# Attention stage: rescheduling of the cache loads, key/value norms and turns, residual carry, and the later query half's sum of squares and RoPE

A Trainium2 kernel in Tile, reviewed for correctness before it was run.

## The reference

~~~python
import math
import jax, jax.numpy as jnp
from jax import lax
import numpy as np
D_MODEL = 1024
BATCH = 1
SEQ = 128
DEPTH = 2
DEC_BATCH = 1
DEC_SEQ = 512
PAST_LEN = 256
GRID_W = 64
N_MIXERS = 2
N_HYENA_LAYERS = (DEPTH + 1) // 2
N_ATTN_LAYERS = DEPTH // 2
N_HEADS = 8
N_KV_HEADS = 2
HEAD_DIM = 128
QKV_DIM = (N_HEADS + 2 * N_KV_HEADS) * HEAD_DIM
Q_BLOCK = 128
ROPE_THETA = 10000.0
QK_EPS = 1e-6
HYENA_ORDER = 2
POS_EMB_DIM = 33
FILTER_WIDTH = 64
N_INNER_MLPS = 2
FAST_DECAY_PCT = 0.3
SLOW_DECAY_PCT = 1.5
DECAY_TARGET = 1e-2
MOD_SHIFT = 0.0
D_FF = 2816
LN_EPS = 1e-5
N_MOD = 6
DN_ALPHA = (2 * DEPTH) ** 0.25
DN_BETA = (8 * DEPTH) ** -0.25
kernel_name = 'hybrid_hyena_gqa_diffusion_step'
F32 = jnp.float32
def _layer_norm(x, g, b):
    xf = x.astype(F32)
    mu = jnp.mean(xf, -1, keepdims=True)
    var = jnp.mean(jnp.square(xf - mu), -1, keepdims=True)
    return ((xf - mu) * lax.rsqrt(var + LN_EPS) * g + b).astype(x.dtype)
def _rms_norm(x, g):
    xf = x.astype(F32)
    return (xf * lax.rsqrt(jnp.mean(jnp.square(xf), -1, keepdims=True) + QK_EPS) * g).astype(x.dtype)
def _dwconv3(x, w, b):
    L = x.shape[1]
    xp = jnp.pad(x, ((0, 0), (1, 1), (0, 0)))
    return xp[:, :L] * w[0] + xp[:, 1:L + 1] * w[1] + xp[:, 2:L + 2] * w[2] + b
def _modulation(cond, w_mod, b_mod):
    m = jax.nn.silu(cond) @ w_mod + b_mod
    return m.reshape(cond.shape[0], 1, N_MOD, D_MODEL)
def _hyena_filters(L, w1, b1, w2, b2, w_out, freq):
    t = jnp.linspace(0.0, 1.0, L, dtype=F32)[:, None]
    n_bands = (POS_EMB_DIM - 1) // 2
    w = 2.0 * math.pi * jnp.arange(L, dtype=F32) / L
    f = jnp.linspace(1e-4, n_bands - 1, n_bands, dtype=F32)
    ang = w[:, None] * f[None, :]
    z = jnp.concatenate([t, jnp.cos(ang), -jnp.sin(ang)], -1)
    h = jnp.sin(freq * (z @ w1 + b1))
    for i in range(N_INNER_MLPS):
        h = jnp.sin(freq * (h @ w2[i] + b2[i]))
    k = (h @ w_out).astype(F32).reshape(L, 2, D_MODEL)
    max_decay = math.log(DECAY_TARGET) / FAST_DECAY_PCT
    min_decay = math.log(DECAY_TARGET) / SLOW_DECAY_PCT
    deltas = jnp.abs(jnp.linspace(min_decay, max_decay, D_MODEL, dtype=F32))
    decay = jnp.exp(-t * deltas)
    return k * (decay + MOD_SHIFT)[:, None, :]
def _bidir_fftconv(u, k, bias):
    L = u.shape[1]
    k_full = jnp.concatenate([k[:, 0], jnp.zeros((1, D_MODEL), F32), k[:0:-1, 1]], 0)
    uf = u.astype(F32)
    y = jnp.fft.irfft(jnp.fft.rfft(uf, n=2 * L, axis=1) * jnp.fft.rfft(k_full, axis=0)[None],
                      n=2 * L, axis=1)[:, :L]
    return (y + uf * bias.astype(F32)).astype(u.dtype)
def _hyena_mixer(h, in_w, in_b, short_w, short_b, pw1, pb1, pw2, pb2, pwout, freq, filt_bias, out_w, out_b):
    L = h.shape[1]
    z = _dwconv3(h @ in_w + in_b, short_w, short_b)
    x0, x1, v = jnp.split(z, HYENA_ORDER + 1, axis=-1)
    k = _hyena_filters(L, pw1, pb1, pw2, pb2, pwout, freq)
    v = _bidir_fftconv(v * x1, k, filt_bias)
    return (x0 * v) @ out_w + out_b
def _qkv_heads(h, w_qkv, b_qkv, q_gain, k_gain):
    B, L, _ = h.shape
    z = h @ w_qkv + b_qkv
    q, k, v = jnp.split(z, [N_HEADS * HEAD_DIM, (N_HEADS + N_KV_HEADS) * HEAD_DIM], axis=-1)
    q = _rms_norm(q.reshape(B, L, N_HEADS, HEAD_DIM), q_gain)
    k = _rms_norm(k.reshape(B, L, N_KV_HEADS, HEAD_DIM), k_gain)
    return q, k, v.reshape(B, L, N_KV_HEADS, HEAD_DIM)
def _axial_rope_tables(L):
    n_rows = L // GRID_W
    rows = jnp.repeat(jnp.arange(n_rows), GRID_W).astype(F32)
    cols = jnp.tile(jnp.arange(GRID_W), n_rows).astype(F32)
    half = HEAD_DIM // 2
    inv = ROPE_THETA ** (-jnp.arange(0, half, 2, dtype=F32) / half)
    ang = jnp.concatenate([rows[:, None] * inv, cols[:, None] * inv], -1)
    return jnp.cos(ang), jnp.sin(ang)
def _apply_rope(x, cos, sin):
    xf = x.astype(F32).reshape(x.shape[:-1] + (HEAD_DIM // 2, 2))
    x1, x2 = xf[..., 0], xf[..., 1]
    c = cos[None, :, None, :]
    s = sin[None, :, None, :]
    return jnp.stack([x1 * c - x2 * s, x1 * s + x2 * c], -1).reshape(x.shape).astype(x.dtype)
def _blocked_gqa(q, k, v):
    B, Lq = q.shape[:2]
    G = N_HEADS // N_KV_HEADS
    nb = Lq // Q_BLOCK
    qb = q.reshape(B, nb, Q_BLOCK, N_KV_HEADS, G, HEAD_DIM).transpose(1, 0, 2, 3, 4, 5)
    kf = k.astype(F32)
    vf = v.astype(F32)
    scale = HEAD_DIM ** -0.5
    def one_block(qblk):
        s = jnp.einsum('bqkgd,bskd->bkgqs', qblk.astype(F32), kf) * scale
        p = jax.nn.softmax(s, axis=-1)
        return jnp.einsum('bkgqs,bskd->bqkgd', p, vf).astype(q.dtype)
    o = lax.map(one_block, qb)
    return o.transpose(1, 0, 2, 3, 4, 5).reshape(B, Lq, N_HEADS * HEAD_DIM)
def _attn_context(h, w_qkv, b_qkv, q_gain, k_gain, w_o, b_o):
    q, k, v = _qkv_heads(h, w_qkv, b_qkv, q_gain, k_gain)
    return _blocked_gqa(q, k, v) @ w_o + b_o, k, v
def _attn_latent(h, k_ctx, v_ctx, w_qkv, b_qkv, q_gain, k_gain, w_o, b_o):
    q, k, v = _qkv_heads(h, w_qkv, b_qkv, q_gain, k_gain)
    cos, sin = _axial_rope_tables(h.shape[1])
    q = _apply_rope(q, cos, sin)
    k = _apply_rope(k, cos, sin)
    k_all = jnp.concatenate([k, k_ctx.astype(k.dtype)], axis=1)
    v_all = jnp.concatenate([v, v_ctx.astype(v.dtype)], axis=1)
    return _blocked_gqa(q, k_all, v_all) @ w_o + b_o
def _conv_ffn(h, w_in, b_in, conv_w, conv_b, w_out, b_out):
    u = _dwconv3(h @ w_in + b_in, conv_w, conv_b)
    g, val = jnp.split(u, 2, axis=-1)
    return (jax.nn.gelu(g) * val) @ w_out + b_out
def _trunk(x, cond, P, cache_k=None, cache_v=None):
    is_ctx = cache_k is None
    new_k, new_v = [], []
    for l in range(DEPTH):
        mods = _modulation(cond, P['w_mod'][l], P['b_mod'][l])
        j = l // N_MIXERS
        h = x * (1.0 + mods[:, :, 1]) + mods[:, :, 0]
        if l % N_MIXERS == 0:
            out = _hyena_mixer(h, P['hy_in_w'][j], P['hy_in_b'][j], P['hy_short_w'][j], P['hy_short_b'][j],
                               P['hy_pos_w1'][j], P['hy_pos_b1'][j], P['hy_pos_w2'][j], P['hy_pos_b2'][j],
                               P['hy_pos_wout'][j], P['hy_freq'][j], P['hy_filt_bias'][j],
                               P['hy_out_w'][j], P['hy_out_b'][j])
        elif is_ctx:
            out, k, v = _attn_context(h, P['at_qkv_w'][j], P['at_qkv_b'][j], P['at_q_gain'][j],
                                      P['at_k_gain'][j], P['at_o_w'][j], P['at_o_b'][j])
            new_k.append(k)
            new_v.append(v)
        else:
            out = _attn_latent(h, cache_k[:, j], cache_v[:, j], P['at_qkv_w'][j], P['at_qkv_b'][j],
                               P['at_q_gain'][j], P['at_k_gain'][j], P['at_o_w'][j], P['at_o_b'][j])
        x = _layer_norm(DN_ALPHA * x + (1.0 + mods[:, :, 2]) * out, P['ln_g'][l, 0], P['ln_b'][l, 0])
        h = x * (1.0 + mods[:, :, 4]) + mods[:, :, 3]
        out = _conv_ffn(h, P['ff_in_w'][l], P['ff_in_b'][l], P['ff_conv_w'][l], P['ff_conv_b'][l],
                        P['ff_out_w'][l], P['ff_out_b'][l])
        x = _layer_norm(DN_ALPHA * x + (1.0 + mods[:, :, 5]) * out, P['ln_g'][l, 1], P['ln_b'][l, 1])
    if is_ctx:
        return x, jnp.stack(new_k, axis=1), jnp.stack(new_v, axis=1)
    return x
def setup_inputs(seed: int = 0) -> dict:
    key = jax.random.key(seed)
    ks = iter(jax.random.split(key, 48))
    def nrm(shape, std):
        return std * jax.random.normal(next(ks), shape, F32)
    D = D_MODEL
    NH, NA = N_HYENA_LAYERS, N_ATTN_LAYERS
    qk_w = nrm((NA, D, (N_HEADS + N_KV_HEADS) * HEAD_DIM), D ** -0.5)
    v_w = nrm((NA, D, N_KV_HEADS * HEAD_DIM), DN_BETA * D ** -0.5)
    return {
        'x_prompt': nrm((BATCH, SEQ, D), 1.0),
        'x_sample': nrm((DEC_BATCH, DEC_SEQ, D), 1.0),
        'cache_k': nrm((DEC_BATCH, NA, PAST_LEN, N_KV_HEADS, HEAD_DIM), 1.0),
        'cache_v': nrm((DEC_BATCH, NA, PAST_LEN, N_KV_HEADS, HEAD_DIM), 0.5),
        'c': nrm((DEC_BATCH, D), 1.0),
        'c_ctx': nrm((D,), 1.0),
        'w_mod': nrm((DEPTH, D, N_MOD * D), 0.2 * D ** -0.5),
        'b_mod': nrm((DEPTH, N_MOD * D), 0.01),
        'ln_g': 1.0 + nrm((DEPTH, 2, D), 0.01),
        'ln_b': nrm((DEPTH, 2, D), 0.01),
        'hy_in_w': nrm((NH, D, (HYENA_ORDER + 1) * D), D ** -0.5),
        'hy_in_b': nrm((NH, (HYENA_ORDER + 1) * D), 0.01),
        'hy_short_w': nrm((NH, 3, (HYENA_ORDER + 1) * D), 3 ** -0.5),
        'hy_short_b': nrm((NH, (HYENA_ORDER + 1) * D), 0.01),
        'hy_pos_w1': nrm((NH, POS_EMB_DIM, FILTER_WIDTH), POS_EMB_DIM ** -0.5),
        'hy_pos_b1': nrm((NH, FILTER_WIDTH), 0.01),
        'hy_pos_w2': nrm((NH, N_INNER_MLPS, FILTER_WIDTH, FILTER_WIDTH), FILTER_WIDTH ** -0.5),
        'hy_pos_b2': nrm((NH, N_INNER_MLPS, FILTER_WIDTH), 0.01),
        'hy_pos_wout': nrm((NH, FILTER_WIDTH, 2 * (HYENA_ORDER - 1) * D), 0.1 * FILTER_WIDTH ** -0.5),
        'hy_freq': 1.0 + nrm((NH, FILTER_WIDTH), 0.01),
        'hy_filt_bias': nrm((NH, D), 0.1),
        'hy_out_w': nrm((NH, D, D), DN_BETA * D ** -0.5),
        'hy_out_b': nrm((NH, D), 0.01),
        'at_qkv_w': jnp.concatenate([qk_w, v_w], axis=-1),
        'at_qkv_b': nrm((NA, QKV_DIM), 0.01),
        'at_q_gain': 1.0 + nrm((NA, HEAD_DIM), 0.01),
        'at_k_gain': 1.0 + nrm((NA, HEAD_DIM), 0.01),
        'at_o_w': nrm((NA, N_HEADS * HEAD_DIM, D), DN_BETA * (N_HEADS * HEAD_DIM) ** -0.5),
        'at_o_b': nrm((NA, D), 0.01),
        'ff_in_w': nrm((DEPTH, D, 2 * D_FF), DN_BETA * D ** -0.5),
        'ff_in_b': nrm((DEPTH, 2 * D_FF), 0.01),
        'ff_conv_w': nrm((DEPTH, 3, 2 * D_FF), 3 ** -0.5),
        'ff_conv_b': nrm((DEPTH, 2 * D_FF), 0.01),
        'ff_out_w': nrm((DEPTH, D_FF, D), DN_BETA * D_FF ** -0.5),
        'ff_out_b': nrm((DEPTH, D), 0.01),
    }
def reference(x_prompt, x_sample, cache_k, cache_v, c, c_ctx, w_mod, b_mod, ln_g, ln_b,
              hy_in_w, hy_in_b, hy_short_w, hy_short_b, hy_pos_w1, hy_pos_b1, hy_pos_w2, hy_pos_b2,
              hy_pos_wout, hy_freq, hy_filt_bias, hy_out_w, hy_out_b,
              at_qkv_w, at_qkv_b, at_q_gain, at_k_gain, at_o_w, at_o_b,
              ff_in_w, ff_in_b, ff_conv_w, ff_conv_b, ff_out_w, ff_out_b):
    P = {
        'w_mod': w_mod, 'b_mod': b_mod, 'ln_g': ln_g, 'ln_b': ln_b,
        'hy_in_w': hy_in_w, 'hy_in_b': hy_in_b, 'hy_short_w': hy_short_w, 'hy_short_b': hy_short_b,
        'hy_pos_w1': hy_pos_w1, 'hy_pos_b1': hy_pos_b1, 'hy_pos_w2': hy_pos_w2, 'hy_pos_b2': hy_pos_b2,
        'hy_pos_wout': hy_pos_wout, 'hy_freq': hy_freq, 'hy_filt_bias': hy_filt_bias,
        'hy_out_w': hy_out_w, 'hy_out_b': hy_out_b,
        'at_qkv_w': at_qkv_w, 'at_qkv_b': at_qkv_b, 'at_q_gain': at_q_gain, 'at_k_gain': at_k_gain,
        'at_o_w': at_o_w, 'at_o_b': at_o_b,
        'ff_in_w': ff_in_w, 'ff_in_b': ff_in_b, 'ff_conv_w': ff_conv_w, 'ff_conv_b': ff_conv_b,
        'ff_out_w': ff_out_w, 'ff_out_b': ff_out_b,
    }
    y_prompt, new_cache_k, new_cache_v = _trunk(x_prompt, c_ctx[None, :], P)
    y_sample = _trunk(x_sample, c, P, cache_k, cache_v)
    return (y_prompt, y_sample, new_cache_k, new_cache_v)
_drawn_inputs = setup_inputs
def setup_inputs(seed=0):
    import zlib
    import numpy as np
    out = dict(_drawn_inputs(seed))
    spreads = {}
    factors = {'cache_k': 8.0,
     'cache_v': 8.0,
     'b_mod': 3.965,
     'ln_g': 2.888,
     'ln_b': 2.8,
     'hy_in_b': 8.0,
     'hy_short_b': 8.0,
     'hy_pos_b1': 8.0,
     'hy_pos_b2': 8.0,
     'hy_freq': 8.0,
     'hy_out_b': 7.876,
     'at_qkv_b': 2.773,
     'at_q_gain': 22.278,
     'at_k_gain': 97.138,
     'at_o_b': 23.835,
     'ff_in_b': 8.0,
     'ff_conv_b': 8.0,
     'ff_out_b': 5.592}
    for name, (base, spread) in spreads.items():
        noise = np.random.default_rng([zlib.crc32(name.encode()), seed]).standard_normal(out[name].shape)
        drawn = base * np.exp(spread * noise) if base else spread * noise
        out[name] = __import__('jax').numpy.asarray(drawn.astype(out[name].dtype))
    for name, factor in factors.items():
        out[name] = (out[name] * factor).astype(out[name].dtype)
    return out
~~~

## The kernel before

This version passed the check below.

Parts that the change does not touch are left out, as marked.

~~~python
import math
from contextlib import ExitStack
import numpy as np
import concourse.bacc as bacc
import concourse.bass as bass
import concourse.tile as tile
from concourse import bass_utils, mybir
from concourse.masks import make_identity
F32 = mybir.dt.float32
F32R = mybir.dt.float32r
I32 = mybir.dt.int32
AF = mybir.ActivationFunctionType
ALU = mybir.AluOpType
AX = mybir.AxisListType
P = 128
D = 1024
KD = D // P
L = 512
LC = 128
NT = L + LC
FF = 2816
KF = FF // P
WC = 644
WO = 642
C0 = 514
ALPHA = 4.0 ** 0.25
SCALE = 128.0 ** -0.5
TWO_PI = 2.0 * math.pi
MAGIC = 1.5 * 2.0 ** 23
TURN = float(np.nextafter(np.float32(TWO_PI), np.float32(0.0)))
LAT3 = (0, 1, 2)
REST = (3, 4)
ALL5 = (0, 1, 2, 3, 4)
def shape_constants():
# ... lines 35 to 68 left out
    cols = np.tile(np.arange(64), L // 64).astype(f4)
# ... lines 70 to 77 left out
COLS = {}
# ... lines 79 to 124 left out
class Parts:
    def __init__(self, pool, name, kt, m, n, offs, spare=None):
        self.spare = spare
        self.pool, self.name, self.m, self.n, self.offs = pool, name, m, n, offs
        self.tiles = [pool.tile([P, m, n], F32, tag=f"{name}{i}", name=f"{name}{i}") for i in range(kt // m)]
# ... lines 130 to 140 left out
    def rest(self, b, k):
        src, n = self.part(k, 2, REST)
        c = k // self.m
        if k % self.m == 0:
            tag = f"{self.name}{c - 1}" if c else f"{self.name}s"
            self.split = (self.spare[0] if self.spare is not None and not c else self.pool).tile([P, 2, self.m, n], F32R, tag=tag, name=f"{self.name}r{c}")
        o = k % self.m
        th, tl = (self.split[:, j, o:o + 2] for j in range(2))
        b.split(src, th, tl)
        return {k + j: self.views(th[:, j], tl[:, j], REST) for j in range(2)}
class Keep:
    def __init__(self, h, groups, acts):
        self.h, self.groups, self.acts = h, groups, acts
    def whl(self, g, wk, n):
        if g not in self.groups:
            return None
        s = self.groups.index(g)
        return [t().rearrange("p k t -> p (k t)")[:, s * 1024:(s + 1) * 1024].rearrange("p (m n) -> p m n", m=wk)
                for t in (lambda: self.h()[2], lambda: self.h()[3])]
    def act(self, k):
        if k not in self.acts:
            return None
        s = self.acts.index(k)
        return [self.h()[i][:, s:s + 1] for i in (0, 1)]
class TokenPass:
    def __init__(self, b, act, kt, w, nn, toks, lo_eng, before=None, tail=0, keep=None, rest=None, ahead=1, lag=2):
# ... lines 167 to 173 left out
        if before:
            self.order = None
        self.next = 0
    def weights(self, k):
        b, g = self.b, k // self.wk
        if g not in self.ws:
            r = k // self.rk
            if r not in self.raws:
                m = min(self.rk, self.kt - r * self.rk)
                raw = b.raw([P, m, self.nn * 512])
                b.nc.sync.dma_start(out=raw, in_=self.w[:, r * self.rk:r * self.rk + m, :])
                self.raws = {r: raw}
            m = min(self.wk, self.kt - g * self.wk)
            kept = self.keep and self.keep.whl(g, self.wk, self.nn * 512)
            if kept:
                self.ws[g] = kept
# ... lines 190 to 195 left out
    def begin(self):
        p = self.before
        kept = p.keep.groups if p.keep else []
        self.ws = {g: p.ws[g] for g in p.ring + kept}
        gs = p.ring + [g for g in range((self.kt + self.wk - 1) // self.wk) if g not in self.ws] + kept
        self.order = [k for g in gs for k in range(g * self.wk, min((g + 1) * self.wk, self.kt))]
    def prep(self, j):
        if self.order is None:
            self.begin()
        while self.next <= min(j, self.kt - 1):
            k = self.order[self.next]
            self.parts[k] = [self.weights(k)]
            if self.before and self.before.rest:
                self.parts[k].append(self.before.rests[k])
            else:
                kept = self.keep and self.keep.act(k)
                self.parts[k] += self.act(k, 1, self.toks, *(kept or ()))
            self.next += 1
            while self.rest and (self.due + self.lag <= k or self.next == self.kt) and self.due < self.kt:
                self.rests.update(self.rest(self.due))
                self.due += 2
    def run(self, done, hooks, follow=None, early=None):
        b, kt, nn = self.b, self.kt, self.nn
        ahead = self.ahead
# ... lines 220 to 227 left out
        for j in range(kt - self.tail):
            self.prep(j + ahead)
            if follow and j + ahead >= kt:
                follow.prep(j + ahead - kt)
            for f in hooks.get(j, ()):
                f()
            for i in self.toks:
                product(j, i)
        self.prep(kt - 1)
        if follow:
            follow.prep(1)
        if early:
            early()
        for t, i in enumerate(self.toks):
            for f in hooks.get(f"t{t}", ()):
                f()
            for j in range(kt - self.tail, kt):
                product(j, i)
            done(i, [outs[i, n] for n in range(nn)])
class Build:
    def __init__(self, ctx, tc, io):
# ... lines 249 to 254 left out
        self.dram = ctx.enter_context(tc.tile_pool(name="dram", bufs=1, space=bass.MemoryType.DRAM))
# ... lines 256 to 258 left out
    def pool(self, stack, name, side=None, bufs=1, space=None):
        kw = {"space": space} if space else {}
        return stack.enter_context(self.tc.tile_pool(name=name, bufs=bufs, side=side, reuse_waits="tile", **kw))
    def open_psum(self):
        self.psum_stack = ExitStack()
        self.p1 = self.pool(self.psum_stack, "p1", bufs=8, space=bass.MemoryType.PSUM)
    def ps1(self):
        return self.p1.tile([P, 512], F32, tag="p1", name=self.uid("p1"))
    def raw(self, shape):
        return self.wp.tile(shape, F32, tag="raw", name=self.uid("raw"), bufs=3)
    def whl(self, shape):
        return self.wp.tile(shape, F32R, tag="whl", name=self.uid("whl"), bufs=6)
    def small(self, shape, dt=F32):
        return self.sp.tile(shape, dt, tag="small", name=self.uid("small"), bufs=5)
    def act_tile(self, shape, dt=F32R):
        return self.sp.tile(shape, dt, tag="act", name=self.uid("act"), bufs=4)
    def tiny(self, shape, tag):
        return self.cst.tile(shape, F32, tag=tag, name=self.uid(tag), bufs=1 if shape[1] > 4 else 2)
    def split(self, full, hi, lo, lo_eng=None):
        self.nc.scalar.copy(out=hi, in_=full)
        (lo_eng or self.nc.vector).tensor_tensor(out=lo, in0=full, in1=hi.bitcast(F32), op=ALU.subtract)
    def mm3(self, out, sh, sl, mh, ml, start, stop):
        mm = self.nc.tensor.matmul
        mm(out, lhsT=sh, rhs=mh, start=start, stop=False)
        mm(out, lhsT=sh, rhs=ml, start=False, stop=False)
        mm(out, lhsT=sl, rhs=mh, start=False, stop=stop)
    def vec(self, name):
        a, b = COLS[name]
        return self.cols[:, a:b]
    def setup(self):
        nc, io, cst = self.nc, self.io, self.cst
        self.cols = cst.tile([P, io["cols"].shape[1]], F32, name="cols")
        nc.sync.dma_start(out=self.cols, in_=io["cols"])
        self.ident = cst.tile([P, P], F32, name="ident")
        make_identity(nc, self.ident)
        self.condT = cst.tile([P, KD, 32], F32, name="condT")
        nc.gpsimd.memset(self.condT, 0.0)
        a = COLS["c"][0]
        nc.scalar.activation(self.condT[:, :, 0:2], self.cols[:, a:a + 16].rearrange("p (i k) -> p k i", i=2), AF.Silu)
        for l in range(2):
            t = self.vec(f"bm{l}")
            nc.gpsimd.tensor_scalar_add(t[:, 8:24], t[:, 8:24], 1.0)
            nc.gpsimd.tensor_scalar_add(t[:, 32:48], t[:, 32:48], 1.0)
        self.turns = cst.tile([P, 1], F32, name="turns")
        nc.vector.tensor_scalar_mul(self.turns, self.vec("freq"), 1.0 / TWO_PI)
        self.modsT = [cst.tile([P, 2, 48], F32, name=f"modsT{l}") for l in range(2)]
        self.zs = []
        for i in range(3):
            t = self.sp.tile([P, WC], F32, name=f"zs{i}")
# ... lines 308 to 321 left out
    def mods_units(self, l, rounds, apart=True):
        nc = self.nc
        for r in rounds:
            ps = None
            for k in range(KD):
                if ps is None:
                    ps = self.ps1()
                raw = self.raw([P, 2048])
# ... lines 330 to 349 left out
    def to_dram_rows(self, vecs, n, name):
# ... lines 351 to 355 left out
        d = self.dram.tile([n, D], F32, name=name)
        nc.sync.dma_start(out=d.rearrange("n (k p) -> (n k) p", p=P), in_=sb)
        return d
    def derive(self, l):
        nc = self.nc
        v = self.cst.tile([P, 9, 8], F32, tag="derv", name=f"derv{l}", bufs=1)
        tmp = self.cst.tile([P, 8], F32, tag="dtmp", name=f"dtmp{l}", bufs=1)
# ... lines 363 to 376 left out
    def derive_next(self):
        nc = self.nc
        v = self.cst.tile([P, 3, 8], F32, name="dervn")
        tmp = self.cst.tile([P, 8], F32, tag="dtmp", name="dtmpn", bufs=1)
# ... lines 381 to 387 left out
    def h_scalars(self, g, b, l, shift, scale, name):
        nc = self.nc
        a = self.cst.tile([P, 2, 8], F32, name=name + "a")
        s = self.cst.tile([P, 2, 8], F32, name=name + "b")
# ... lines 392 to 396 left out
    def bcast(self, pool, dram_row, bufs=3):
        t = pool.tile([P, D], F32, tag="bc", name=self.uid("bc"), bufs=bufs)
        self.nc.sync.dma_start(out=t, in_=dram_row.broadcast_to([P, D]))
        return t
    def open_h(self, stack, ffn=None):
        hp = self.pool(stack, self.uid("hp"), side="right")
        if ffn is not None:
            self.fv = hp.tile([P, 220], F32, name=f"fv{ffn}")
            self.nc.sync.dma_start(out=self.fv, in_=self.io["fv"][ffn])
        return tuple(hp.tile([P, KD, n], F32R, name=self.uid(s)) for s, n in (("hhA", 384), ("hlA", 384), ("hhB", 256), ("hlB", 256)))
# ... lines 407 to 488 left out
    def fm_tile(self, raw, half, h):
        ws = self.fm_weights(raw, half)
        return self.fm_chunk(ws, h[0], h[1], 384), self.fm_chunk(ws, h[2], h[3], 256)
    def fm_tiles(self, parts, h, pending, ws=None):
        a = []
        ws = ws or [self.fm_weights(*p) for p in parts]
# ... lines 495 to 533 left out
    def out_projection(self, passes, xs, gates, finish, hooks=None, final=None, early=None, mid=None, after=None, at=None):
        nc, whole = self.nc, len(passes) == 2
        def done(i, ps, n0=0, between=None):
            g = gates()[1 if i == 4 else 0]
            ts = []
# ... lines 539 to 545 left out
            for t, cs in ts:
                nc.vector.tensor_tensor(out=xs[i][:, cs], in0=xs[i][:, cs], in1=t, op=ALU.add)
        def last(i, ps):
            done(i, ps, 0 if whole else 1, mid if i == 4 else None)
            if final:
# ... lines 551 to 561 left out
        return [lambda i=i: finish(i, xs[i]) for i in REST]
    def carry(self, xs, d, eng, tile, single=False):
        for r, op, part in ((0, ALU.mult, xs), (1, ALU.add, xs[:4]), (2, ALU.add, xs[4:])):
            t = tile([P, D])
# ... lines 566 to 587 left out
    def filter_mlp(self, fp):
# ... lines 589 to 595 left out
        hs = fp.tile([P, NT], F32R, name="hs")
# ... lines 597 to 600 left out
    def filter_consts(self, fp):
        nc, io = self.nc, self.io
        self.fch = fp.tile([P, 4, 2, 256], F32R, name="fch")
        self.fcl = fp.tile([P, 4, 2, 256], F32R, name="fcl")
# ... lines 605 to 608 left out
        self.fcd = fp.tile([P, 2, P], F32, name="fcd")
        nc.sync.dma_start(out=self.fcd, in_=io["k_cdft"][:, 0:2])
    def filter_weights(self, fp, g):
        nc, io = self.nc, self.io
        raw = fp.tile([P, 2, 256], F32, tag="wor", name=f"wor{g}", bufs=2)
        nc.sync.dma_start(out=raw, in_=io["wout"][:, g])
        dec = fp.tile([P, 5, 256], F32, tag="dec", name=f"dec{g}", bufs=2)
        nc.sync.dma_start(out=dec, in_=io["k_decay"][:, g])
        fb = fp.tile([1, 256], F32, tag="fb", name=f"fb{g}", bufs=2)
# ... lines 618 to 621 left out
        sh = fp.tile([P, 512], F32R, tag="wsh", name=f"wsh{g}", bufs=1)
        sl = fp.tile([P, 512], F32R, tag="wsl", name=f"wsl{g}", bufs=1)
        self.split(sd.rearrange("p a c -> p (a c)"), sh, sl, nc.gpsimd)
        return sh, sl, dec, fb
    def filter_taps(self, fp, g, ws):
# ... lines 627 to 629 left out
        for t in (0, 1, 2, 3, 4):
# ... lines 631 to 634 left out
            kt = fp.tile([P, 2, 256], F32, tag="ktc" if t == 4 else "kt", name=f"kt{g}_{t}", bufs=2 if t == 4 else 3)
            nc.vector.tensor_tensor(out=kt, in0=ps.rearrange("p (a c) -> p a c", a=2),
                                    in1=dec[:, t:t + 1].broadcast_to([P, 2, 256]), op=ALU.mult)
            if t in (0, 4):
                z = fp.tile([1, 256], F32, tag="z0", name=f"z0_{g}_{t}", bufs=1)
# ... lines 640 to 643 left out
            else:
                a = fp.tile([P, 2, 256], F32R, tag=f"kth{t}", name=f"kth{g}_{t}", bufs=2)
                b = fp.tile([P, 2, 256], F32R, tag=f"ktl{t}", name=f"ktl{g}_{t}", bufs=2)
# ... lines 647 to 654 left out
    def filter_spectrum(self, fp, g, kst, taps):
# ... lines 656 to 658 left out
        d = self.dram.tile([P, 5, 512], F32, name=f"Kd{g}")
# ... lines 660 to 717 left out
    def hyena(self, h, xy, fill, kst, hy, ready, before, xs):
# ... lines 719 to 723 left out
        for d in range(2):
            ch = hy.tile([P, 2, 2, 256], F32R, name=f"dfth{d}")
            cl = hy.tile([P, 2, 2, 256], F32R, name=f"dftl{d}")
# ... lines 727 to 729 left out
        cd = hy.tile([P, 4, P], F32, name="cdft")
# ... lines 731 to 743 left out
        def begin(g):
            q = Group()
            q.eo, q.uc = {}, {}
            q.K = hy.tile([P, 5, 512], F32, tag="K", name=f"Kr{g}")
            nc.sync.dma_start(out=q.K, in_=kst[g])
            return q
        def gated(q, half, t1, tv):
# ... lines 751 to 753 left out
            uc = hy.tile([P, P], F32, tag="uc", name=self.uid("uc"), bufs=2)
            nc.vector.tensor_tensor(out=uc, in0=t1[:, C0:WO], in1=tv[:, C0:WO], op=ALU.mult)
            eo = hy.tile([P, 2, 256], F32, tag="eo", name=self.uid("eo"), bufs=2)
# ... lines 757 to 759 left out
        def turn(q, half):
# ... lines 761 to 770 left out
            eh = hy.tile([P, 4, 256], F32R, tag="eh", name=self.uid("eh"))
            el = hy.tile([P, 4, 256], F32R, tag="el", name=self.uid("el"))
            ec = hy.tile([P, 256], F32, tag="ec", name=self.uid("ec"))
# ... lines 774 to 777 left out
        def spectrum(g, q):
            eh, el, ec = q.e
            K = q.K
            zh = hy.tile([P, 4, 2, 256], F32R, tag="zh", name=self.uid("zh"))
            zl = hy.tile([P, 4, 2, 256], F32R, tag="zl", name=self.uid("zl"))
# ... lines 783 to 808 left out
            yc = hy.tile([P, 2, 256], F32, tag="yc", name=self.uid("yc"))
# ... lines 810 to 819 left out
        def inverse(g, z, x0s):
            zh, zl, yc = z
            for half in range(2):
# ... lines 823 to 825 left out
                for dst, z0 in ((0, 0), (1, 2)):
                    out = ps[:, dst * 256:(dst + 1) * 256]
                    for m in range(2):
                        for f in range(2):
                            self.mm3(out, zh[:, z0 + m, f, cs], zl[:, z0 + m, f, cs], ih[:, m, f], il[:, m, f],
                                     m == 0 and f == 0, m == 1 and f == 1)
                for m in range(2):
                    nc.tensor.matmul(pc[:, 0:LC], lhsT=yc[:, m, cs], rhs=cd[:, 2 + m], start=(m == 0), stop=(m == 1))
                T = self.act_tile([P, 256], F32)
# ... lines 835 to 844 left out
        for g in range(4):
            q = begin(g)
            if g == 3:
                for _ in fill:
                    pass
                next(ready)
            if g == 0:
                first = self.fm_tiles([tile_of(1, 0, 0), tile_of(2, 0, 0), tile_of(1, 0, 1)], h, [])
            else:
                first = [None] * 3
            t1 = conv(1, g, 0, first[0])
            if g == 3:
                next(ready, None)
            tv = conv(2, g, 0, first[1])
            gated(q, 0, t1, tv)
            if g in (1, 2, 3):
                next(skip)
            if g:
                inverse(g - 1, z[g - 1], x0s[g - 1])
            t1 = conv(1, g, 1, first[2])
            turn(q, 0)
            if g == 3:
                next(skip)
            tv = conv(2, g, 1)
            gated(q, 1, t1, tv)
            if g in (1, 2, 3):
                next(skip)
            x0s[g] = [conv(0, g, 0)]
            turn(q, 1)
            if g == 3:
                next(skip)
            x0s[g].append(conv(0, g, 1))
            if g == 3:
                before()
            z[g] = spectrum(g, q)
        return lambda: inverse(3, z[3], x0s[3])
    def ffn_first(self, l, part):
        w, v = self.io["ff_in"][l], self.nc.vector
# ... lines 883 to 886 left out
        for j in ((0,), (1, 2), (3,))[part]:
            ws.append(self.fm_weights(*parts[j], j == 0, v))
    def ffn_in(self, l, h, hid, fill, pending, late, ready, ahead):
        nc = self.nc
        w = self.io["ff_in"][l]
        for j in range(0, KF, 2):
            if j >= 14:
                next(late, None)
            if j:
                rg = self.fm_load(w[j // 2])
                rv = self.fm_load(w[11 + j // 2])
            got = self.fm_tiles(*self.first[:1], h, pending, self.first[1]) if j == 0 else []
            for half in range(2):
                o = j + half
                pg, pv = (got[2 * half + t] if 2 * half + t < len(got) else None for t in range(2))
                pg = pg or self.fm_tile(rg, half, h)
                for _ in range(2 if o in (3, 5, 7, 9, 11, 13) else 1):
                    next(fill, None)
                tg = self.conv_tile(pg, self.fv, o, 44)
                nc.scalar.activation(tg, tg, AF.Gelu_apprx_tanh)
                pv = pv or self.fm_tile(rv, half, h)
                if o >= KF - 2:
                    for f in ready:
                        next(f, None)
                if o == KF - 1:
                    ahead()
# ... lines 913 to 922 left out
    def attention(self, h, hstack, ap, oT, outs, pending, first, xs):
        nc, io, tc = self.nc, self.io, self.tc
        kTh = ap.tile([P, 2, 768], F32R, name="kTh")
        kTl = ap.tile([P, 2, 768], F32R, name="kTl")
        vh = ap.tile([P, 6, 256], F32R, name="vh")
        vl = ap.tile([P, 6, 256], F32R, name="vl")
        qT = oT
        kc = ap.tile([P, 2, P], F32, name="kc")
        vc = ap.tile([P, 256], F32, name="vc")
        st = ExitStack()
        rp2 = ap
        rp = self.pool(st, "rope")
        gains, tabs, qb = [], [], {}
        def bias(c0):
            qb[c0] = rp.tile([P, 512], F32, tag="qkvb", name=f"qkvb{c0}", bufs=2)
            nc.sync.dma_start(out=qb[c0], in_=io["qkv_b"][:, c0:c0 + 512].broadcast_to([P, 512]))
        def prepare():
            bias(1024)
# ... lines 941 to 944 left out
            g = rp.tile([P, 2, P], F32, name="gains")
# ... lines 946 to 949 left out
            for t, nm in enumerate(("k", "q")):
                ta = rp.tile([P, 4, P], F32, name=f"{nm}ta")
                tb = rp.tile([P, 4, P], F32, name=f"{nm}tb")
# ... lines 953 to 955 left out
                tabs.append((ta, tb))
                yield
        def caches():
            cv = self.small([P, 2, 256])
            nc.sync.dma_start(out=cv, in_=io["cv"])
            self.split(cv, vh[:, 4:6], vl[:, 4:6])
            ck = self.small([P, 2, 256])
            nc.sync.dma_start(out=ck, in_=io["ck"])
            self.split(ck, kTh[:, :, 512:768], kTl[:, :, 512:768])
        zb = {}
        def biased(c0, nh, toks):
            def done(i, ps):
                z = self.small([P, 4, P])
                nc.vector.tensor_tensor(out=z.rearrange("p h d -> p (h d)"), in0=ps[0], in1=qb[c0], op=ALU.add)
                zb[c0, i] = z
                squares(c0, nh, toks, i)
                if nh == 4 and i:
                    q_norm(c0 // 512, i - 1)
            return done
        scales = {}
        def scratch(c0, nh):
            if c0 == 512:
                t = rp.tile([P, 512], F32, tag="qkvb", name=self.uid("qkvb"), bufs=2)
                return t.rearrange("p (h d) -> p h d", h=nh)
            return self.act_tile([P, nh, P], F32)
        sums = {}
        def squares(c0, nh, toks, i):
            if c0 not in sums:
                sums[c0] = self.tiny([P, nh * len(toks)], f"ss{nh * len(toks)}")
            t = toks.index(i)
            sq = scratch(c0, nh)
            for j in range(nh):
                nc.scalar.activation(sq[:, j], zb[c0, i][:, j], AF.Square, accum_out=sums[c0][:, t * nh + j:t * nh + j + 1])
        def rms(c0, nh, toks):
            n = nh * len(toks)
            ss = sums.pop(c0)
            nc.vector.tensor_scalar_mul(ss, ss, 1.0 / P)
            rs = self.tiny([P, n, 1], f"rq{n}")
            self.rstd(ss, rs.rearrange("p h o -> p (h o)"), n, 1)
            if nh == 4:
                ng = rp2.tile([P, n], F32, name=f"ng{c0}")
                ps = rp2.tile([P, n], F32, name=f"ps{c0}")
# ... lines 998 to 1000 left out
                for t, i in enumerate(toks):
                    scales[c0, i] = ng[:, t * nh:(t + 1) * nh], ps[:, t * nh:(t + 1) * nh]
                return
            for t, i in enumerate(toks):
                scales[c0, i] = rs[:, t * nh:(t + 1) * nh]
        def normed(z, nh, i, isk, rs, c0):
            if rs is not None:
                nc.vector.tensor_tensor(out=z, in0=z, in1=rs.broadcast_to([P, nh, P]), op=ALU.mult)
            if i == 4:
                nc.vector.tensor_tensor(out=z, in0=z, in1=gains[isk].broadcast_to([P, nh, P]), op=ALU.mult)
                return
            ta, tb = tabs[isk]
            sq = scratch(c0, nh)
            nc.gpsimd.tensor_tensor(out=sq.rearrange("p h (d t) -> p h d t", t=2),
                                    in0=z.rearrange("p h (d t) -> p h d t", t=2)[:, :, :, ::-1],
# ... lines 1016 to 1019 left out
        def turn_heads(z, nh):
# ... lines 1021 to 1023 left out
            return ps[:, 0:nh * P].rearrange("p (h t) -> p h t", h=nh)
        def kv_norm(i):
            z = zb[1024, i]
            vv = z[:, 2:4].rearrange("p h d -> p (h d)")
            if i == 4:
                nc.scalar.copy(out=vc, in_=vv)
                nc.sync.dma_start(out=outs[3], in_=vc)
            else:
                self.split(vv, vh[:, i], vl[:, i])
            normed(z[:, 0:2], 2, i, 0, scales[1024, i], 1024)
            if i == 4:
                nc.sync.dma_start(out=outs[2], in_=z[:, 0:2].rearrange("p h d -> p (h d)"))
        def kv_turn(i):
            v = turn_heads(zb.pop((1024, i)), 2)
            if i == 4:
                nc.scalar.copy(out=kc, in_=v)
            else:
                self.split(v, kTh[:, :, i * P:(i + 1) * P], kTl[:, :, i * P:(i + 1) * P])
        def q_norm(n, i):
            normed(zb[n * 512, i], 4, i, 1, None, n * 512)
        def q_turn(n, i):
            v = turn_heads(zb.pop((n * 512, i)), 4)
            nc.scalar.copy(out=qT.four(n)[:, :, i * P:(i + 1) * P], in_=v)
        def plan(*items):
            d = {}
            for k, f, *a in items:
                d.setdefault(k, []).append(lambda f=f, a=a: f(*a))
            return d
        heads = {}
        def head_rows(hd):
            heads[hd] = [self.act_tile([P, 512]) for _ in range(2)]
            self.split(qT.at(hd)[:, 0:512], *heads[hd])
        def products(u, j, out):
            qs, ks = slice(u % 4 * P, (u % 4 + 1) * P), slice(j * 384, (j + 1) * 384)
            qh, ql = heads[u // 4]
            self.mm3(out, qh[:, qs], ql[:, qs], kTh[:, u // 16, ks], kTl[:, u // 16, ks], True, True)
# ... lines 1060 to 1072 left out
                products(u, j, s[j][:, 0:384])
                nc.vector.tensor_reduce(out=mx[:, j:j + 1], in_=s[j][:, 0:384], axis=AX.X, op=ALU.max)
            ng, sc = row_scales(u)
            nc.vector.tensor_scalar(out=mx[:, 0:1], in0=mx[:, 0:1], scalar1=mx[:, 1:2], scalar2=ng, op0=ALU.max, op1=ALU.mult)
            for j in range(2):
                nc.scalar.activation(pr[:, j], s[j][:, 0:384], AF.Exp, bias=mx[:, 0:1], scale=sc, accum_out=sm[:, j:j + 1])
            nc.vector.tensor_tensor(out=sm[:, 0:1], in0=sm[:, 0:1], in1=sm[:, 1:2], op=ALU.add)
            normalise(u, pr, sm[:, 0:1])
        def normalise(u, pr, sm):
            nc.vector.reciprocal(out=sm, in_=sm)
            nc.gpsimd.tensor_scalar(out=pr, in0=pr, scalar1=sm, scalar2=0.0, op0=ALU.mult, op1=ALU.add)
            probs[u] = pr
        ps = [first, self.qkv_pass(h, 2, REST, first)] + [self.qkv_pass(h, c, ALL5) for c in (0, 1)]
        prep = prepare()
        carry = self.carry(xs, self.dn, nc.vector, lambda s: rp.tile(s, F32, tag="row", name=self.uid("row"), bufs=2), True)
        ps[0].run(biased(1024, 2, LAT3), plan((1, next, prep), (2, next, prep), (3, pending[0]), ("t0", pending[1]), ("t1", next, prep),
                                              ("t2", caches)), ps[1])
        ps[1].run(biased(1024, 2, REST), plan((0, rms, 1024, 2, LAT3), (0, kv_norm, 0), (1, kv_norm, 1), ("t0", kv_turn, 0),
                                              ("t0", kv_norm, 2), ("t1", kv_turn, 1)), ps[2])
        ps[2].run(biased(0, 4, ALL5), plan((0, rms, 1024, 2, REST), (0, kv_norm, 3), (1, kv_norm, 4), (1, kv_turn, 2), (2, next, carry),
                                           (3, next, carry), (3, next, carry), ("t0", kv_turn, 3), ("t0", next, carry), ("t1", kv_turn, 4),
                                           ("t1", next, carry)), ps[3])
        ps[3].run(biased(512, 4, ALL5), plan((0, bias, 512), (0, q_norm, 0, 4), (0, rms, 0, 4, ALL5), *[(i, q_turn, 0, i) for i in range(4)],
                                             *[(i, next, carry) for i in range(4)], ("t0", next, carry), ("t0", q_turn, 0, 4),
                                             *[(f"t{u + 2}", first_scores, u) for u in range(2)]))
        for _ in carry:
            pass
        q_norm(1, 4)
        hstack.close()
        self.psum_stack.close()
        with ExitStack() as st2:
            pp = self.pool(st2, "pp", side="right", bufs=2)
            sp2 = self.pool(st2, "sp2", bufs=2, space=bass.MemoryType.PSUM)
            self.p1 = self.pool(st2, "spt", bufs=4, space=bass.MemoryType.PSUM)
            def context_scores(grp):
                ps = self.ps1().rearrange("p (h t) -> p h t", h=4)
                pr = pp.tile([P, 4, P], F32, tag="pc", name=self.uid("pc"), bufs=1)
                mx, sm = self.tiny([P, 4], "mx4"), self.tiny([P, 4, 1], "sm4")
                for j in range(4):
                    nc.tensor.matmul(ps[:, j], lhsT=qT.at(4 * grp + j)[:, 512:640], rhs=kc[:, grp], start=True, stop=True)
                nc.vector.tensor_reduce(out=mx, in_=ps, axis=AX.X, op=ALU.max)
                ng, sc = scales[512 * grp, 4]
                nc.vector.tensor_tensor(out=mx, in0=mx, in1=ng, op=ALU.mult)
# ... lines 1116 to 1120 left out
            def context_turn(grp):
                ptc = pp.tile([P, 512], F32, tag="ptc", name=self.uid("ptc"), bufs=1)
# ... lines 1123 to 1128 left out
            def scores(u):
                if u % 4 == 0 and u // 4 not in heads:
                    head_rows(u // 4)
                s = sp2.tile([P, 2, 512], F32, tag="s", name=self.uid("s"))
                for j in range(2):
                    products(u, j, s[:, j, 0:384])
                pr = spare_rows(u) if u < 12 else pp.tile([P, 2, 384], F32, tag="pr", name=self.uid("pr"), bufs=4)
# ... lines 1136 to 1141 left out
            def turned(u, pr, ph, pl):
                for b in range(2):
                    pt = self.ps1()
                    for j in range(3):
                        nc.tensor.transpose(out=pt[:, j * P:(j + 1) * P], in_=pr[:, b, j * P:(j + 1) * P], identity=self.ident)
                    v = pt[:, 0:384].rearrange("p (t q) -> p t q", t=3)
                    cs = slice((u % 2) * P, (u % 2 + 1) * P)
                    self.split(v, ph[:, 3 * b:3 * b + 3, cs], pl[:, 3 * b:3 * b + 3, cs])
            def values(u, ph, pl):
                hd, qh = u // 4, (u % 4) // 2
                vs = slice((hd // 4) * P, (hd // 4 + 1) * P)
                po = self.ps1()
                for j in range(6):
                    self.mm3(po[:, 0:256], vh[:, j, vs], vl[:, j, vs], ph[:, j], pl[:, j], j == 0, j == 5)
                nc.scalar.copy(out=oT.at(hd)[:, qh * 256:(qh + 1) * 256], in_=po[:, 0:256])
            extra = plan((3, rms, 512, 4, ALL5), *[(2 * i + 1, q_turn, 1, i) for i in range(5)], (10, st.close),
                         *[(9 + 8 * g + d, f, g) for g in range(2) for d, f in ((0, context_scores), (2, context_turn), (3, context_values))])
            late = None
            for u in range(32):
                if u + 2 < 32:
                    scores(u + 2)
                for f in extra.get(u, ()):
                    f()
                if u % 2 == 0:
                    ph = pp.tile([P, 6, 256], F32R, tag="ph", name=self.uid("ph"))
                    pl = pp.tile([P, 6, 256], F32R, tag="pl", name=self.uid("pl"))
                turned(u, probs.pop(u), ph, pl)
                if late:
                    values(*late)
                    late = None
                if u % 2 == 1:
# ... lines 1173 to 1175 left out
    def run(self, outs):
        nc, tc, io = self.nc, self.tc, self.io
        self.setup()
        hstack, xyst, hyst = (ExitStack() for _ in range(3))
        h = self.open_h(hstack)
        kst = {}
        with ExitStack() as st:
            fp = self.pool(st, "fp")
            self.fz = self.act_tile([P, 320], F32)
            self.fm = self.act_tile([P, 4, P], F32)
# ... lines 1186 to 1188 left out
            mlp = self.filter_mlp(fp)
            next(mlp)
            ws = self.filter_weights(fp, 0)
            next(mlp)
            next(m0)
            self.filter_consts(fp)
            next(mlp, None)
            next(m0)
            taps = self.filter_taps(fp, 0, ws)
            ws, rounds = {}, {0: (2, 1, 1, 0), 1: (1, 0, 1, 0)}
            def at(g, spot):
# ... lines 1200 to 1202 left out
                for _ in range(rounds.get(g, (0,) * 4)[spot]):
                    next(m0, None)
                if (g, spot) == (2, 2):
                    self.first_h(h)
            for g in range(4):
                spec = self.filter_spectrum(fp, g, kst, taps)
                at(g, 0)
                next(spec)
                at(g, 1)
                if g < 3:
                    taps = self.filter_taps(fp, g + 1, ws[g + 1])
                at(g, 2)
                next(spec, None)
                at(g, 3)
            self.store()
        env = {}
        xp = self.pool(self.ctx, "xp")
        xs = [xp.tile([P, D], F32, name=f"x{i}") for i in range(4)]
# ... lines 1221 to 1224 left out
        act = self.act_split(xy)
        passes = self.out_passes(act, KD, io["hy_out"], lambda: env["h"], 3, 5)
        last = self.hyena(h, xy, self.mods_units(0, (1, 2)), kst, hy, self.derive(0), lambda: passes[0].prep(1), xs)
        hstack.close()
        xs.append(self.pool(self.ctx, "xp4", side="right").tile([P, D], F32, name="x4"))
        hstack, bst = ExitStack(), ExitStack()
        def open_ln(dram, row, fields, ffn=None):
            env["bc"] = self.pool(bst, self.uid("bc"))
# ... lines 1233 to 1238 left out
        def hook():
            last()
            hyst.close()
            spare.append(self.pool(bst, "xysp"))
            nc.sync.dma_start(out=xs[4], in_=io["xr"][L:NT, :])
# ... lines 1244 to 1246 left out
            open_ln(self.dv[0], 0, (self.ln_g(0, 0), self.ln_b(0, 0), 0, 3, 4, "s01"), 0)
        pending = self.out_projection(passes, xs, lambda: env["gates"], finish, {3: [hook]}, None,
                                      *[lambda i=i: self.ffn_first(0, i) for i in range(3)], (2, "t0", "t1"))
        bst.close()
        xyst.close()
        late = self.carry(xs, self.dv[0][4:7], nc.vector, self.raw)
        for l in range(2):
            hst = ExitStack()
            hid = Parts(self.pool(hst, f"hid{l}"), f"hid{l}_", KF, 2, WO, {0: 0, 1: P, 2: 2 * P, 3: 3 * P, 4: C0})
            act = self.act_split(hid)
            passes = self.out_passes(act, KF, io["ff_out"][l], lambda: env["h"], end=8 + 2 * l)
            fill = self.mods_units(1, (0, 1, 2)) if l == 0 else iter(())
            ready = [self.derive(1), self.derive_next()] if l == 0 else []
            self.ffn_in(l, env["h"], hid, fill, pending, late, ready, lambda: passes[0].prep(0))
            hstack.close()
            if l == 0:
                open_ln(self.dv[0], 2, (self.ln_g(0, 1), self.ln_b(0, 1), 1, 0, 1, "s10"))
                env["qkv"] = []
                def qkv(j):
                    if not env["qkv"]:
                        env["qkv"].append(self.qkv_pass(env["h"], 2, LAT3))
                    env["qkv"][0].prep(j)
                pending = self.out_projection(passes, xs, lambda: env["gates"], finish, None, None,
                                              *[lambda j=j: qkv(j) for j in (1, 3, 5)])
            else:
                open_ln(self.dv[1], 2, None)
                env["h"] = self.open_h(bst)
                y1 = self.bcast(env["bc"], io["ln_g"])
                y2 = env["bc"].tile([P, D], F32, name="lnb")
                nc.sync.dma_start(out=y2, in_=io["ln_b"].broadcast_to([P, D]))
                def final(i, mv, rs, c):
                    out = outs[0] if i == 4 else outs[1][i * P:(i + 1) * P, :]
                    for n in range(2):
# ... lines 1280 to 1283 left out
                        nc.sync.dma_start(out=out[:, cs], in_=x)
                self.out_projection(passes, xs, lambda: env["gates"], None, None, final)
            bst.close()
            hst.close()
            if l == 1:
                break
            ast = ExitStack()
            oT = Parts(self.pool(ast, "oTp"), "oT", KD, 4, NT, {i: i * P for i in range(5)})
            with ExitStack() as st:
                self.attention(env["h"], hstack, self.pool(st, "ap"), oT, outs, pending, env["qkv"][0], xs)
            open_ln(self.dv[1], 0, (self.ln_g(1, 0), self.ln_b(1, 0), 1, 3, 4, "s11"), 1)
            act = self.act_split(oT)
            pending = self.out_projection(self.out_passes(act, KD, io["at_o"], lambda: env["h"], 5), xs, lambda: env["gates"], finish,
                                          None, None, *[lambda i=i: self.ffn_first(1, i) for i in range(3)], (0, 1, "t0"))
            late = self.carry(xs, self.dv[1][4:7], nc.vector, self.raw)
# ... lines 1299 to 1301 left out
_OUTS = [(LC, D), (L, D), (LC, 256), (LC, 256)]
def kernel(**inputs):
# ... lines 1304 to 1307 left out
    io = {n[3:]: nc.dram_tensor(n, a.shape, mybir.dt.from_np(a.dtype), kind="ExternalInput").ap() for n, a in arrays.items()}
    outs = [nc.dram_tensor(f"out_{i}", s, F32, kind="ExternalOutput").ap() for i, s in enumerate(_OUTS)]
# ... lines 1310 to 1316 left out
~~~

## The change

The change evens out vector and scalar engine work around the QKV projections. Cache loading, most of the key/value norms and two of the turns move to later hooks, and the residual carry is packed into the last projection pass. For query heads 4 to 7, the squares and `q_norm` of tokens 2 to 4 (with the RoPE of tokens 2 and 3) move into the score loop, with the RMS step moved later to match. A new helper, `queued`, uses `issue_after` so that the delayed work cannot be issued ahead of the last instruction already traced on each of the same engines.

~~~diff
--- before.py
+++ after.py
@@ -281,8 +281,16 @@
         mm = self.nc.tensor.matmul
         mm(out, lhsT=sh, rhs=mh, start=start, stop=False)
         mm(out, lhsT=sh, rhs=ml, start=False, stop=False)
         mm(out, lhsT=sl, rhs=mh, start=False, stop=stop)
+    def queued(self, f, *engines):
+        done = self.nc.cur_bb.bb.instructions
+        with ExitStack() as st:
+            for e in engines or (mybir.EngineType.DVE,):
+                last = next((i for i in reversed(done) if i.engine == e), None)
+                if last is not None:
+                    st.enter_context(self.tc.issue_after(last))
+            return f()
     def vec(self, name):
         a, b = COLS[name]
         return self.cols[:, a:b]
     def setup(self):
@@ -967,8 +975,10 @@
             def done(i, ps):
                 z = self.small([P, 4, P])
                 nc.vector.tensor_tensor(out=z.rearrange("p h d -> p (h d)"), in0=ps[0], in1=qb[c0], op=ALU.add)
                 zb[c0, i] = z
+                if c0 == 512 and i > 1:
+                    return
                 squares(c0, nh, toks, i)
                 if nh == 4 and i:
                     q_norm(c0 // 512, i - 1)
             return done
@@ -1040,8 +1050,13 @@
             else:
                 self.split(v, kTh[:, :, i * P:(i + 1) * P], kTl[:, :, i * P:(i + 1) * P])
         def q_norm(n, i):
             normed(zb[n * 512, i], 4, i, 1, None, n * 512)
+        def q_late(i):
+            self.queued(lambda: (squares(512, 4, ALL5, i), q_norm(1, i)), mybir.EngineType.DVE, mybir.EngineType.Activation, mybir.EngineType.Pool)
+        def carried(n):
+            for _ in range(n):
+                self.queued(lambda: next(carry, None))
         def q_turn(n, i):
             v = turn_heads(zb.pop((n * 512, i)), 4)
             nc.scalar.copy(out=qT.four(n)[:, :, i * P:(i + 1) * P], in_=v)
         def plan(*items):
@@ -1084,21 +1099,18 @@
             probs[u] = pr
         ps = [first, self.qkv_pass(h, 2, REST, first)] + [self.qkv_pass(h, c, ALL5) for c in (0, 1)]
         prep = prepare()
         carry = self.carry(xs, self.dn, nc.vector, lambda s: rp.tile(s, F32, tag="row", name=self.uid("row"), bufs=2), True)
-        ps[0].run(biased(1024, 2, LAT3), plan((1, next, prep), (2, next, prep), (3, pending[0]), ("t0", pending[1]), ("t1", next, prep),
-                                              ("t2", caches)), ps[1])
-        ps[1].run(biased(1024, 2, REST), plan((0, rms, 1024, 2, LAT3), (0, kv_norm, 0), (1, kv_norm, 1), ("t0", kv_turn, 0),
-                                              ("t0", kv_norm, 2), ("t1", kv_turn, 1)), ps[2])
-        ps[2].run(biased(0, 4, ALL5), plan((0, rms, 1024, 2, REST), (0, kv_norm, 3), (1, kv_norm, 4), (1, kv_turn, 2), (2, next, carry),
-                                           (3, next, carry), (3, next, carry), ("t0", kv_turn, 3), ("t0", next, carry), ("t1", kv_turn, 4),
-                                           ("t1", next, carry)), ps[3])
+        ps[0].run(biased(1024, 2, LAT3), plan((1, next, prep), (2, next, prep), (3, pending[0]), ("t0", pending[1]), ("t1", next, prep)), ps[1])
+        ps[1].run(biased(1024, 2, REST), plan((0, rms, 1024, 2, LAT3), (1, kv_norm, 0), (2, kv_norm, 1), (3, kv_norm, 2), ("t1", kv_turn, 0)), ps[2])
+        ps[2].run(biased(0, 4, ALL5), plan((0, kv_turn, 1), (0, rms, 1024, 2, REST), (1, kv_turn, 2), (1, kv_norm, 3), (2, kv_norm, 4),
+                                           (3, caches), ("t0", kv_turn, 3), ("t1", kv_turn, 4)), ps[3])
         ps[3].run(biased(512, 4, ALL5), plan((0, bias, 512), (0, q_norm, 0, 4), (0, rms, 0, 4, ALL5), *[(i, q_turn, 0, i) for i in range(4)],
-                                             *[(i, next, carry) for i in range(4)], ("t0", next, carry), ("t0", q_turn, 0, 4),
+                                             *[(i, carried, n) for i, n in ((0, 2), (1, 3), (2, 3), (3, 2))], ("t0", q_turn, 0, 4),
                                              *[(f"t{u + 2}", first_scores, u) for u in range(2)]))
         for _ in carry:
             pass
-        q_norm(1, 4)
+        q_norm(1, 1)
         hstack.close()
         self.psum_stack.close()
         with ExitStack() as st2:
             pp = self.pool(st2, "pp", side="right", bufs=2)
@@ -1153,9 +1165,10 @@
                 po = self.ps1()
                 for j in range(6):
                     self.mm3(po[:, 0:256], vh[:, j, vs], vl[:, j, vs], ph[:, j], pl[:, j], j == 0, j == 5)
                 nc.scalar.copy(out=oT.at(hd)[:, qh * 256:(qh + 1) * 256], in_=po[:, 0:256])
-            extra = plan((3, rms, 512, 4, ALL5), *[(2 * i + 1, q_turn, 1, i) for i in range(5)], (10, st.close),
+            extra = plan((8, rms, 512, 4, ALL5), *[(2 * i, q_late, i) for i in range(2, 5)], *[(2 * i + 1, q_turn, 1, i) for i in range(5)],
+                         (10, st.close),
                          *[(9 + 8 * g + d, f, g) for g in range(2) for d, f in ((0, context_scores), (2, context_turn), (3, context_values))])
             late = None
             for u in range(32):
                 if u + 2 < 32:
~~~

## The check

The check is the build for the chip, then a run in the instruction-level simulator with its race detector on. The run must end, and the outputs must be finite and agree with the reference within bounds. The ways it can end:

A. it passes
B. a data race: two accesses to the same memory (SBUF, PSUM or DRAM) that nothing orders, a PSUM bank conflict among them
C. a semaphore race: a wait that different increments can meet, or an increment or clear that is not ordered with a wait and can change what the wait sees
D. deadlock or hang: instructions wait on each other for ever, whether the build finds the cycle, the simulator stops, or the run times out
E. NaN or inf turns up in an output or on the way
F. wrong values: finite, but they differ from the reference by more than the check allows
G. a read of memory that was never written or still holds another tile's data, or an access out of bounds
H. the build refuses the kernel: no space, an operand or instruction that the hardware rules do not allow, or a check of the builder such as low-precision accumulation
I. the chip stops the program with an error

## The review, before the run

**Least trusted: `sums[512]` at u = 8.** `biased` now returns early through `if c0 == 512 and i > 1: return`. The last projection pass therefore calls `squares` for tokens 0 and 1 only. The `ss20` tile is [P, 20], and token t owns columns 4t to 4t+3.

- Pass 3, `done(0)` and `done(1)`: columns 0:4 and 4:8 are written.
- u = 4, `q_late(2)`: columns 8:12.
- u = 6, `q_late(3)`: columns 12:16.
- u = 8: `rms` and `q_late(4)` share this key.

`plan` keeps argument order through `d.setdefault(k, []).append(...)`. The arguments begin `(8, rms, 512, 4, ALL5)`, and the `q_late` items follow. At u = 8, `rms` therefore runs before `q_late(4)`.

`rms` executes `ss = sums.pop(c0)` and then `nc.vector.tensor_scalar_mul(ss, ss, 1.0 / P)` over all 20 columns. Columns 16:20 have no writer in this tile.

`tiny` gives `bufs=1` to a shape wider than 4, so the slot is the one the c0 = 0 sums used. Its columns 16:20 still belong to that earlier tile, and the simulator refuses such a read. Tile cannot repair this with a wait, because no write to those columns of this tile was ever traced.

`q_late(4)` then finds `c0 not in sums` and allocates a second `ss20`. It writes columns 16:20 there, and nothing reads them. Even without the refusal, `scales[512, 4]` would come from the wrong sums and spoil the context attention of heads 4 to 7. In the previous version every square came before `rms` at u = 3. Key 9 would have been late enough: `scales[512, i]` is first needed by `scores(16)`, traced at u = 14.

**`small` slots (5).** After pass 1, `zb[1024, 1..4]` fill four of the five. `kv_turn(0)` is traced at pass 1 `t1`, and `kv_turn(1)` and `kv_turn(2)` at pass 2 hooks 0 and 1. All three precede `caches` at hook 3, so `cv`, `ck` and the first query row get freed slots. `kv_turn(3)` and `kv_turn(4)` free the next two, and `cv` and `ck` free the last two. In pass 3 each `q_turn(0, i)` precedes the write that needs its slot. No slot cycle is visible.

**`qkvb` slots (2).** `qb[512]` holds one through `done(4)`, and the scratch tiles take turns in the other. `q_late` finishes with `rp` at u = 8, before `st.close` at u = 10. Token 4 needs scratch only for its squares, because `normed` returns early for it. Safe.

**Norm and turn order.** `kv_norm(0..2)` follow the first `rms`, and `kv_norm(3)` and `kv_norm(4)` follow the second. Each `kv_turn` follows its norm. `q_norm(1, 1)` follows the pass and precedes `q_turn(1, 1)` at u = 3. `q_late(i)` at 2i precedes `q_turn(1, i)` at 2i+1. Safe.

**Cache data.** `caches` at pass 2 hook 3 fills `kTh[:, :, 512:768]` and `vh[:, 4:6]` before `first_scores` in pass 3. Safe.

**Carry.** The old plan made 10 `next` calls and the new one makes 2+3+3+2 = 10. The final drain loop remains. Safe.

**`queued`.** The edges run from an instruction already traced to later ones on the same engine, so they point forward and cannot form a cycle alone. They are NoSync edges; Tile still generates the data waits. The remaining risk is whether the instruction list and nested contexts behave as assumed.

**PSUM.** Five pass outputs plus the turns fit the eight `p1` buffers, and Tile orders each turn's evacuation. No dtype, matmul group flag or operand shape changes.

Chances: A 3%, B 1%, C 1%, D 3%, E 3%, F 3%, G 83%, H 2%, I 1%.

Forecast: G.

## The result

The version read memory that it had not written, or went out of bounds.

~~~text
RuntimeError: Attempt to read data for sbuf tensor ss20_1148_8889 (id: 1002) accessed memory that's potentially conflicting with
  - ss20_1109_8626 (line 276, 
~~~

## The repair

A later version passed the same check. Against the failing version:

~~~diff
--- before.py
+++ after.py
@@ -1160,19 +1160,19 @@
                     cs = slice((u % 2) * P, (u % 2 + 1) * P)
                     self.split(v, ph[:, 3 * b:3 * b + 3, cs], pl[:, 3 * b:3 * b + 3, cs])
             def values(u, ph, pl):
                 hd, qh = u // 4, (u % 4) // 2
                 vs = slice((hd // 4) * P, (hd // 4 + 1) * P)
                 po = self.ps1()
                 for j in range(6):
                     self.mm3(po[:, 0:256], vh[:, j, vs], vl[:, j, vs], ph[:, j], pl[:, j], j == 0, j == 5)
                 nc.scalar.copy(out=oT.at(hd)[:, qh * 256:(qh + 1) * 256], in_=po[:, 0:256])
-            extra = plan((8, rms, 512, 4, ALL5), *[(2 * i, q_late, i) for i in range(2, 5)], *[(2 * i + 1, q_turn, 1, i) for i in range(5)],
+            extra = plan((9, rms, 512, 4, ALL5), *[(2 * i, q_late, i) for i in range(2, 5)], *[(2 * i + 1, q_turn, 1, i) for i in range(5)],
                          (10, st.close),
                          *[(9 + 8 * g + d, f, g) for g in range(2) for d, f in ((0, context_scores), (2, context_turn), (3, context_values))])
             late = None
             for u in range(32):
                 if u + 2 < 32:
                     scores(u + 2)
                 for f in extra.get(u, ()):
                     f()
                 if u % 2 == 0:
~~~

## Why

**The fault.** It lies in two lines of the change that do not agree. The early return `if c0 == 512 and i > 1: return` takes the squares of tokens 2, 3 and 4 out of the last projection pass. `extra` then places `(8, rms, 512, 4, ALL5)` ahead of `*[(2 * i, q_late, i) for i in range(2, 5)]`, whose last item, `q_late(4)`, also has key 8.

`plan` appends under each key in argument order, and the loop runs `for f in extra.get(u, ()): f()`. At u = 8 the order is therefore `rms`, then `q_late(4)`.

**The columns.** `squares` writes `t * nh + j` with nh = 4:

- pass 3, tokens 0 and 1: columns 0 to 7
- u = 4, `q_late(2)`: columns 8 to 11
- u = 6, `q_late(3)`: columns 12 to 15
- u = 8, `rms`: pops the tile and reads all 20 columns in `nc.vector.tensor_scalar_mul(ss, ss, 1.0 / P)`
- u = 8, `q_late(4)`: finds `c0 not in sums`, makes another tile and writes its columns 16 to 19, which no `rms` reads

**The message.** In the printed code the tag `ss20` comes only from nh 4 times five tokens, so c0 = 0 and c0 = 512 share it. `tiny` gives a 20-column tile `bufs=1`, hence one slot. Columns 16 to 19 of the second tile still hold the bytes of the first. The tool reports a read of `ss20_1148_8889` that conflicts with `ss20_1109_8626`. Counting back from the hunk header at 281, line 276 is the `return self.cst.tile(...)` of `tiny`.

**The repair.** It changes one key, `(8, rms, …)` to `(9, rms, …)`. `q_late(4)` at u = 8 now finds the key in `sums` and fills columns 16 to 19 of the same tile. `rms` at u = 9 reads 20 written columns, and no stray third tile is made. This cures the data flow and does not merely silence the check.

Key 9 is still in time. `rms` comes before `st.close` at u = 10 and before `scores(16)`, which is called at u = 14 and is the first `scores` call for head 4. `context_scores(1)` comes at u = 17.

**What has no part in it.** The repaired version keeps `queued`, `carried`, the moved `caches` and the moved norms and turns, and it passes.

**Not settled.** The message is cut off and does not name the reading instruction. `rms` is the only printed reader of the sums. Its first read is the multiply, and the body of `rstd` is left out.

## On a chip

The code indicates that it would do harm, though this was not run: `rms` would take whatever the shared slot still holds in columns 16 to 19, left from the sums of heads 0 to 3, as the sums of heads 4 to 7 for token tile 4. The scales in `scales[512, 4]`, and with them the context attention and the prompt output, would then be wrong with no error; the refusal by tile ownership is the simulator's, and that a chip has no such check rests on nothing shown.

## The review in hindsight

The review was right in both letter and cause. The deciding step was to list the writers of `ss20` column by column and set them against the argument order that `plan` keeps. That turned two items with the same key, 8, into a definite order: `rms` before `q_late(4)`.

It then used `bufs=1` in `tiny` to say whose bytes lie in columns 16:20. The message agrees with that: it sets one `ss20` tile against an earlier one.

It also wrote "Key 9 would have been late enough", which is the repair that passed. The places it closed as safe, namely the `small` and `qkvb` slots, the norm and turn order, the cache data, the carry count and PSUM, are all unchanged in the passing version, and so is `queued`, where it had left a risk open. No flaw that bears on the forecast appears.

## What to carry to other kernels

When the writes that fill one tile are split over later hooks, list every column's writer and the trip on which it runs, and check that the consumer of the whole tile comes after the last of them. Where hooks share a key, read how the table orders them; here argument order put the reader before the last writer. A dictionary that makes a tile when its key is missing hides such a mistake, because the late writer quietly gets a new tile while the reader of a one-slot tag meets the previous tile's bytes.
